# A change to a kernel

A Trainium2 kernel in raw Bass. Each change is traced through the code before it is run; then its result is given, and at the end why.

## The inputs

From the reference program:

~~~python
D_MODEL = 1024
BATCH = 1
SEQ = 512
DEPTH = 1
CHUNK = 64
Q_BLOCK = 128
NORM_EPS = 1e-6
MLA_HEADS = 8
MLA_Q_RANK = 384
MLA_KV_RANK = 256
MLA_NOPE = 64
MLA_ROPE = 32
MLA_QK_DIM = MLA_NOPE + MLA_ROPE
MLA_V = 64
ROPE_THETA = 10000.0
FOX_HEADS = 8
FOX_HEAD_DIM = 64
FOX_WIDTH = FOX_HEADS * FOX_HEAD_DIM
SSM_HEADS = 16
SSM_HEAD_DIM = 64
SSM_INNER = SSM_HEADS * SSM_HEAD_DIM
SSM_GROUPS = 2
SSM_STATE = 128
SSM_CONV = 4
SSM_XBC = SSM_INNER + 2 * SSM_GROUPS * SSM_STATE
D_FF = 2816
FFN_CONV = 3
N_BRANCH = 3
MLA_OUT = MLA_HEADS * MLA_V
MLA_IN = MLA_Q_RANK + MLA_KV_RANK + MLA_ROPE
FOX_IN = 3 * FOX_WIDTH + FOX_HEADS
SSM_IN = SSM_INNER + SSM_XBC + SSM_HEADS
GATE_IN = N_BRANCH * D_MODEL
D_IN = MLA_IN + FOX_IN + SSM_IN + GATE_IN
PLE_DIM = 256
BRANCH_WIDTH = D_MODEL // 2
N_BRANCH_2 = 4
SG_BLOCK = 128
SG_GROUPS = 4
SG_WIDTH = BRANCH_WIDTH
GLA_HEADS = 4
GLA_DK = 64
GLA_DV = BRANCH_WIDTH // GLA_HEADS
GLA_RANK = 16
GLA_TAU = 16.0
ATT_HEADS = 8
ATT_BAND = 9
def setup_inputs(seed=0):
    out = dict(first_inputs(seed))
    for name, value in second_inputs(seed + 1).items():
        if name != "x":
            out[name + "_2"] = value
    return out
def setup_inputs(seed=0):
    import zlib
    import numpy as np
    out = dict(_drawn_inputs(seed))
    spreads = {}
    factors = {'norm_mix_g': 3.041,
     'b_gate': 8.0,
     'mla_q_norm_g': 8.0,
     'mla_kv_norm_g': 8.0,
     'mla_q_gain': 8.0,
     'mla_k_gain': 8.0,
     'fox_q_gain': 8.0,
     'fox_k_gain': 8.0,
     'ssm_conv_b': 22.78,
     'ssm_D': 180.979,
     'ssm_norm_g': 20.242,
     'norm_ffn_g': 3.566,
     'ffn_conv_b': 7.219,
     'sg_ln_g_2': 42.073,
     'sg_ln_b_2': 172.765,
     'gla_b_a_2': 5.881,
     'gla_norm_g_2': 37.459,
     'conv_dw_b_2': 19.132,
     'conv_ln_g_2': 145.233,
     'conv_ln_b_2': 200.0,
     'b_gate_2': 29.6,
     'norm3_g_2': 200.0,
     'b_ple_gate_2': 200.0,
     'norm1_g_2': 2.783,
     'sg_b_2': 29.363,
     'gla_w_a2_2': 3.502,
     'att_rel_bias_2': 24.466,
     'norm2_g_2': 8.0,
     'p_2': 8.0,
     'w_ple_gate_2': 8.0,
     'w_ple_2': 8.0}
    for name, (base, spread) in spreads.items():
        noise = np.random.default_rng([zlib.crc32(name.encode()), seed]).standard_normal(out[name].shape)
        drawn = base * np.exp(spread * noise) if base else spread * noise
        out[name] = __import__('jax').numpy.asarray(drawn.astype(out[name].dtype))
    for name, factor in factors.items():
        out[name] = (out[name] * factor).astype(out[name].dtype)
    return out
~~~

## The kernel

This version passes the check below. Parts that the changes do not touch are left out, as marked.

~~~python
from contextlib import ExitStack
import numpy as np
import concourse.bass as bass
from concourse import mybir
F32 = mybir.dt.float32
F32R = mybir.dt.float32r
I32 = mybir.dt.int32
ALU = mybir.AluOpType
ACT = mybir.ActivationFunctionType
AX = mybir.AxisListType.X
P = 128
EPS = 1e-6
# ... lines 13 to 16 left out
def build(nc, A, out):
    S, DM = A["x"].shape[1:]
# ... lines 19 to 31 left out
    RING = 3
# ... lines 33 to 42 left out
    first, second = ([(n, *x) for x in branch_order(4)] for n in range(2))
# ... lines 44 to 50 left out
    with ExitStack() as ctx:
        def sb(name, shape, dt=F32):
            return ctx.enter_context(nc.sbuf_tensor(name, shape, dt))
        def sem(name):
            return ctx.enter_context(nc.semaphore(name))
# ... lines 56 to 70 left out
        with ExitStack() as again:
            WL = again.enter_context(nc.sbuf_tensor("WL", [P, RING, SLAB], F32R))
        W = sb("W", [P, RING, SLAB])
# ... lines 74 to 133 left out
        def at(off, *shape, area=None):
            n = int(np.prod(shape))
            v = (arena if area is None else area)[:, off:off + n]
            if len(shape) == 1:
                return v
            names = "abcd"[:len(shape)]
            return v.rearrange(f"p ({' '.join(names)}) -> p {' '.join(names)}",
                               **{c: s for c, s in zip(names, shape)})
# ... lines 142 to 161 left out
        ple_added = sem("ple_added")
        sums_turned = sem("sums_turned")
        ple_in = sem("ple_in")
        ple_squared = sem("ple_squared")
        ple_mean = sem("ple_mean")
        out_done = sem("out_done")
        act_chain = sem("act_chain")
        dve_chain = sem("dve_chain")
        pool_chain = sem("pool_chain")
        var_ready = sem("var_ready")
        root_ready = sem("root_ready")
        par_ready = sem("par_ready")
        ssq_ready = sem("ssq_ready")
        square_sums = sem("square_sums")
        head_sums = sem("head_sums")
        squares_in = sem("squares_in")
        xn_ready = sem("xn_ready")
        norm_low = sem("norm_low")
        norm_root = sem("norm_root")
        one_in = sem("one_in")
        diagonals_ready = sem("diagonals_ready")
        gain_in = sem("gain_in")
        mask_ready = sem("mask_ready")
        head_squares = sem("head_squares")
        dve_taps = sem("dve_taps")
        cos_arg = sem("cos_arg")
        cos_done = sem("cos_done")
        rst_ready = sem("rst_ready")
        dt_ready = sem("dt_ready")
        gr_done = sem("gr_done")
        decay_in = sem("decay_in")
        heads_ready = sem("heads_ready")
        probs_ready = sem("probs_ready")
        weights_ready = sem("weights_ready")
        odd_weights_ready = sem("odd_weights_ready")
        sums_inverted = sem("sums_inverted")
        pairs_out = sem("pairs_out")
        soft_ready = sem("soft_ready")
        f_ready = sem("f_ready")
        acc_ready = sem("acc_ready")
        act_ready = sem("act_ready")
        y_split = sem("y_split")
        sum_ready = sem("sum_ready")
        prod_ready = sem("prod_ready")
        merged_ready = sem("merged_ready")
        sgu_out = sem("sgu_out")
        conf_out = sem("conf_out")
        x_ready = sem("x_ready")
        h_ready = sem("h_ready")
        ssm_rows = sem("ssm_rows")
        ssm_exp = sem("ssm_exp")
        decay_ready = sem("decay_ready")
        mix_ready = sem("mix_ready")
        xdt_ready = sem("xdt_ready")
        yc_ready = sem("yc_ready")
        yn_ready = sem("yn_ready")
        rel_in = sem("rel_in")
        rel_tab = sem("rel_tab")
        rel_out = sem("rel_out")
        rel_tiles = sem("rel_tiles")
        load_in = sem("load_in")
        pool_zero = sem("pool_zero")
        gate_bias_ready = sem("gate_bias_ready")
        decay_sums_ready = sem("decay_sums_ready")
        decay_exps_ready = sem("decay_exps_ready")
        decayed_keys_ready = sem("decayed_keys_ready")
        gla_out_ready = sem("gla_out_ready")
        sgu_values_ready = sem("sgu_values_ready")
        sgu_weights_ready = sem("sgu_weights_ready")
        conv_centred = sem("conv_centred")
        conv_squared = sem("conv_squared")
        conv_added = sem("conv_added")
        conv_scaled = sem("conv_scaled")
        conv_root_ready = sem("conv_root_ready")
        xw_ready = sem("xw_ready")
        xd_ready = sem("xd_ready")
        ssm_rs = sem("ssm_rs")
        ple_gates_ready = sem("ple_gates_ready")
        b11_in, b12_in, b21_in, b22_in = sem("b11_in"), sem("b12_in"), sem("b21_in"), sem("b22_in")
        f1_in = [sem(f"f1_in{j}") for j in range(4)]
        t1_made, t2_made, t3_made, t4_made = sem("t1_made"), sem("t2_made"), sem("t3_made"), sem("t4_made")
        part_done = sem("part_done")
        chain_read = sem("chain_read")
        squared = sem("squared")
        s1_made, s2_made, s3_made, s4_made = sem("s1_made"), sem("s2_made"), sem("s3_made"), sem("s4_made")
        form_hi = sem("form_hi")
        a_forms, b_forms, c_forms = sem("a_forms"), sem("b_forms"), sem("c_forms")
        rel_dram = nc.dram_tensor("rel_dram", [HEADS, 640], F32, kind="Internal").ap()
        col = {}
        place = []
        def param(name, ap, n):
            start = place[-1][1] + place[-1][2] if place else 0
            if start // P != (start + n - 1) // P:
                start = (start // P + 1) * P
            place.append((ap, start, n))
            col[name] = start
        def win(c0, c1, name="w_in"):
            return A[name][0, :, c0:c1].rearrange("(k p) n -> p k n", p=P)
        def xn_at(n, t):
            off = XN + t * DM if n not in XN_OF else XN_OF[n][t // 2] + t % 2 * DM
            return at(off, DM)
        def turned(s):
            return s - s % 2 if s // 2 % NT < 2 else s
        def weights(p, s):
            n = (s // 2 % NT + 1) * P
            return p[s // 2 % NT][:, s % 2 * n:s % 2 * n + n]
        def turned_weights(pts, s):
            return weights(pts, s)
        def step_of(tags, step):
            j = step % STEPS
            return tags[step // STEPS], j, j // NT, j % NT
        def by_tile(*places):
            return [v[:, 0:2 * (t + 1) * P] for t, v in enumerate(places)]
        def heads_p():
            q = beside(2112, 1536)
            return by_tile(q[:, 0:256], q[:, 256:768], q[:, 768:1536], at(4608, 1024))
        def heads_pt():
            a, b = at(11840, 768), at(23552, 1792)
            return by_tile(a[:, 0:256], a[:, 256:768], b[:, 0:768], b[:, 768:1792])
        def band_p():
            q = at(18432, 2560)
            return by_tile(q[:, 0:256], q[:, 256:768], q[:, 768:1536], q[:, 1536:2560])
        def band_pt():
            q = at(0, 2560)
            return by_tile(q[:, 0:256], q[:, 256:768], q[:, 768:1536], q[:, 1536:2560])
        def krows(name):
            return A[name].rearrange("l (k p) -> (l k) p", p=P)
        param("mix_g", krows("norm_mix_g"), KT)
        param("b_gate", krows("b_gate"), 3 * KT)
        param("q_g", krows("mla_q_norm_g"), QR // P)
        param("kv_g", krows("mla_kv_norm_g"), KVR // P)
        param("ssm_b", krows("ssm_conv_b"), 12)
        param("ssm_w", A["ssm_conv_w"].rearrange("l t (k p) -> (l t k) p", p=P), 48)
        param("ssm_g", krows("ssm_norm_g"), KT)
        param("ffn_g", krows("norm_ffn_g"), KT)
        param("norm1", krows("norm1_g_2"), KT)
        for j in range(3):
            param(f"ffn_w{j}", A["ffn_conv_w"][:, j, :].rearrange("l (k p) -> (l k) p", p=P), 2 * FT)
        param("ffn_b", krows("ffn_conv_b"), 2 * FT)
        param("gla_g", krows("gla_norm_g_2"), 4)
        param("gla_b", krows("gla_b_a_2"), 2)
        param("dw_b", krows("conv_dw_b_2"), 4)
        param("dw_w", A["conv_dw_w_2"].rearrange("l t (k p) -> (l t k) p", p=P), 31 * 4)
        param("cl_g", krows("conv_ln_g_2"), 4)
        param("cl_b", krows("conv_ln_b_2"), 4)
        param("b_gate2", A["b_gate_2"].rearrange("l n (k p) -> (l n k) p", p=P), 4 * KT)
        param("norm2", krows("norm2_g_2"), KT)
        param("norm3", krows("norm3_g_2"), KT)
        param("mla_qg", A["mla_q_gain"], 1)
        param("mla_kg", A["mla_k_gain"], 1)
        param("fox_qg", A["fox_q_gain"], 1)
        param("fox_kg", A["fox_k_gain"], 1)
        NPAR = (place[-1][1] + place[-1][2] + P - 1) // P
        assert NPAR <= 6, NPAR
        def pcol(name, k, n=1):
            return par[:, col[name] + k:col[name] + k + n]
        HOME, DONE = {}, {}
        slabs = []
        release = []
        stage_slabs = []
        stage_done = []
        XN, JUNK = 16384, 20480
        TAPS = A["conv_dw_w_2"].shape[1]
        FIRST_TAPS = 8
        TAP_ORDER = [(j, c) for cs in ((0, 1), (2, 3)) for j in range(FIRST_TAPS) for c in cs]
        TAP_ORDER += [(j, c) for j in range(FIRST_TAPS, TAPS) for c in range(4)]
        TAPS_SLAB, LAST_TAPS = 10, 10
# ... lines 329 to 332 left out
        def use(eng, name):
            eng.wait_ge(pe_done, DONE[name])
            return ps[HOME[name][0]]
        def freed(ins, name):
            ins.then_inc(bank_free[HOME[name][0]], 1)
        def taken(eng, name):
            eng.wait_ge(bank_free[HOME[name][0]], HOME[name][1] + 1)
# ... lines 340 to 349 left out
        FORM_HI, FORM_LO, RAW_SLOTS, RELU, SQ = 0, 7168, 14336, 22528, 23552
# ... lines 351 to 377 left out
        def _(pe):
# ... lines 379 to 421 left out
            def gemm_t_long(name, full, c0, src, half=0, k0=0, kn=None, between=None):
# ... lines 423 to 425 left out
                for ks in starts:
# ... lines 427 to 430 left out
                    for t in range(NT):
# ... lines 432 to 439 left out
                        elif t == NT - 1:
# ... lines 441 to 961 left out
            def pe_ffn2():
                for c in range(CHUNKS):
                    for j in range(4):
# ... lines 965 to 969 left out
                        if i == 0:
                            gemm_f_by_halves(("f1", i), w, 2)
                            ring[:] = [6, 7, 2, 3]
                        else:
                            gemm_f(("f1", i), w, KT, 0, 2, hn)
# ... lines 975 to 977 left out
            def part_products(c):
                for m, (name, f, group, source, t0, cols) in enumerate(PARTS):
# ... lines 980 to 983 left out
                    for t in range(2):
# ... lines 985 to 989 left out
                        for k in range(PAIRS):
                            if t == 0:
                                forms = a_forms if f == 0 else b_forms if f <= 3 else c_forms
# ... lines 993 to 1234 left out
        def _(act):
# ... lines 1236 to 1286 left out
            def square(t, nth):
                junk = at(JUNK, NT, DM)[:, t, :] if nth != 4 else at(RELU + t % 2 * DM, DM)
                act.activation(junk, X[:, t, :], ACT.Square, accum_out=stat[:, t:t + 1])\
# ... lines 1290 to 1359 left out
            def act_mla():
                cg, sq = split_at(2048, 5, S), at(15360, 5, S)
                taken(act, ("par", 0))
                for i in range(5):
                    b = result(("c", i))
                    act.activation(sq[:, i, :], b[:, :], ACT.Square).then_inc(squares_in, 1)
# ... lines 1366 to 1379 left out
                for t in range(NT):
                    taken(act, ("uq", t, 1))
                    ins = act.activation(sq[:, t], Q[:, t], ACT.Square)
# ... lines 1383 to 1395 left out
                act.activation(at(19456, 3072).rearrange("p (a d) -> p a d", d=DQ),
                               K.rearrange("p t h d -> p (t h) d"), ACT.Square).then_inc(head_squares, 1)
# ... lines 1398 to 1437 left out
            def fox_squares(T):
                Tv = T.rearrange("p t h d -> p (t h) d")[:, :, 0:HD]
                act.activation(beside(2112, 3 * HEADS, HD), Tv[:, 0:3 * HEADS], ACT.Square)
                act.activation(at(6656, HEADS, HD), Tv[:, 3 * HEADS:], ACT.Square).then_inc(head_squares, 1)
# ... lines 1442 to 1445 left out
            def act_ssm():
                SZ = at(8192, NT, DM)
                raw, acc, BC = at(20480, 2, 516), at(21512, 3, S), at(16384, 4, S)
# ... lines 1449 to 1469 left out
                for c in range(12):
# ... lines 1471 to 1473 left out
                    freed(act.activation(raw[:, c % 2, 3:3 + S], b[:, :], ACT.Copy), ("xbc", c))
# ... lines 1475 to 1480 left out
                def decay(i):
# ... lines 1482 to 1485 left out
                    freed(act.activation(M[:, i % 3, :], b[:, :], ACT.Relu, scale=-1.0), ("ai", i // 4, i % 4))
                    taken(act, ("ai", i // 4, i % 4))
                    act.activation(M[:, i % 3, :], M[:, i % 3, :], ACT.Exp, scale=-1.0).then_inc(decay_ready, 1)
                def sum_squares(t):
                    act.wait_ge(x_ready, t + 1)
                    act.activation(SZ[:, t, :], xt[:, t, :], ACT.Square, accum_out=stat[:, t:t + 1])\
# ... lines 1492 to 1566 left out
            def act_ffn1(i0, i1):
                raw, acc, p, hh = at(12288, 2, 2, 516), at(14352, 2, 2, S), at(16400, 2, S), split_at(0, i1 - i0, S)
# ... lines 1569 to 1576 left out
                for i in range(i0, i1 + 2):
                    if i < i1:
                        for c in range(2):
# ... lines 1580 to 1582 left out
                            freed(act.activation(raw[:, i % 2, c, 2:2 + S], b[:, :], ACT.Copy), (("up", i), c))
# ... lines 1584 to 1605 left out
            def act_gla():
# ... lines 1607 to 1617 left out
                act.activation(la, la, ACT.Ln, bias=1.0).then_inc(soft_ready, 1)
                v, r = at(14336, NT, 512), at(12288, NT, 512)
                for t in range(NT):
                    b = result(("gv", t, 0))
                    freed(act.activation(v[:, t, :], b[:, :], ACT.Copy), ("gv", t, 0))
                cum, ke = at(2048, 2, S), at(3072, 2, S)
                act.wait_ge(decay_sums_ready, 1)
                for c in range(2):
                    for j in range(8):
                        act.activation(ke[:, c, j * 64:(j + 1) * 64], cum[:, c, j * 64:(j + 1) * 64], ACT.Exp,
                                       scale=-1.0, bias=cum[:, c, j * 64 + 63:j * 64 + 64])
                act.activation(stat2[:, 8:24], cum[:, :, :].rearrange("p c (j l) -> p (c j) l", l=64)[:, :, 63],
                               ACT.Exp).then_inc(decay_exps_ready, 1)
                qz, kd = at(8192, 4, S), at(10240, 2, S)
                act.wait_ge(pool_zero, 6)
                for c in range(2):
                    b = result(("gqk", 2 + c))
                    freed(act.activation(kd[:, c, :], b[:, :], ACT.Copy), ("gqk", 2 + c))
                act_conv_squares()
                for c in range(2):
                    b = result(("gqk", c))
                    for j in range(2):
                        rs = slice(64 * j, 64 * j + 64)
                        ins = act.activation(qz[rs, 2 * c + j, :], b[rs, :], ACT.Copy, scale=64 ** -0.5)
                    freed(ins, ("gqk", c))
                split(slab_of["gr", 0, 0])
                taken(act, "cvar")
                act.activation(at(11776, S), at(11776, S), ACT.Sqrt).then_inc(conv_root_ready, 1)
                act_conv_out()
                for t in range(NT):
                    split(slab_of["gr", t, 0] + 1)
                    act.wait_ge(gr_done, t + 1)
                    freed(act.activation(r[:, t, :], ps[HOME["gr", t, 0][0]][:, :], ACT.Silu), ("gr", t, 0))
                def squares(t):
                    b = use(act, ("go", t))
                    act.activation(at(10240, NT, 512)[:, t, :], b[:, :], ACT.Square)
                    freed(act.activation(at(22528, NT, 512)[:, t, :], b[:, :], ACT.Copy), ("go", t))
                    root(stat[:, 4 * t:4 * t + 4])
                split(slab_of[("G2", "g", 0, 0), 0] + 1)
                squares(0)
                squares(1)
                gate_out("G2", 0, "g", 0, 0)
                squares(2)
                squares(3)
                gate_out("G2", 0, "g", 0, 1)
                dst = at(2048, 4, S)
                for k in range(4):
                    b = use(act, ("goT", k))
                    freed(act.activation(dst[:, k, :], b[:, :], ACT.Copy, scale=pcol("gla_g", k)), ("goT", k))
            def act_sgu():
                act.dma_start(at(25344, 256)[0:16, :], A["gla_w_a2_2"][0]).then_inc(decay_in, 16)
                act.dma_start(at(12288, 4, P), A["sg_w_2"][0].rearrange("g i j -> i g j")).then_inc(load_in, 16)
                act.dma_start(at(13312, 512), A["sg_ln_g_2"][0].partition_broadcast(P)).then_inc(load_in, 16)
                act.dma_start(at(13824, 512), A["sg_ln_b_2"][0].partition_broadcast(P)).then_inc(load_in, 16)
                act.dma_start(at(14336, 512), A["sg_b_2"][0].rearrange("g i -> (g i)").partition_broadcast(P))\
                    .then_inc(load_in, 16)
                v, u = at(10240, NT, 512), at(8192, 4, S)
                for t in range(NT):
                    b = result(("sv", t, 0))
                    freed(act.activation(v[:, t, :], b[:, :], ACT.Gelu_apprx_tanh), ("sv", t, 0))
                split(slab_of["su", 2])
                root(stat[:, 0:4])
                for c in range(4):
                    b = result(("su", c))
                    freed(act.activation(u[:, c, :], b[:, :], ACT.Gelu_apprx_tanh), ("su", c))
            def act_convin():
                G = at(8192, 4, S)
                for c in range(4):
                    b = result(("cg", c))
                    freed(act.activation(G[:, c, :], b[:, :], ACT.Sigmoid), ("cg", c))
                split(slab_of["ca", 3] + 1)
            def act_conv_squares():
                y, sq = at(CONV, 4, S), at(18432, 4, S)
                for c in range(4):
                    act.wait_ge(conv_centred, c + 1)
                    act.activation(sq[:, c, :], y[:, c, :], ACT.Square).then_inc(conv_squared, 1)
            def act_conv_out():
                y = at(CONV, 4, S)
                for c in range(4):
                    act.wait_ge(conv_scaled, c + 1)
                    act.activation(y[:, c, :], y[:, c, :], ACT.Silu, scale=pcol("cl_g", c),
                                   bias=pcol("cl_b", c)).then_inc(conf_out, 1)
            def act_ffn2():
# ... lines 1701 to 1717 stand in the diff
                def second_tile(i):
                    act.wait_ge(s1_made, i + 1)
                    high(i, 1, 3)
                    act.wait_ge(s4_made, i + 1)
                    high(i, 4, 3)
                for c in range(CHUNKS):
                    for j in range(4):
                        i, n = 4 * c + j, f2_slabs[11 * c + j]
                        if j > 0:
                            relu(i - 1, 1)
                            second_tile(i - 1)
                        relu(i, 0)
                        act.wait_ge(squared, 2 * i + 1)
                        high(i, 0, 1)
                        split(n + 2)
                    n = f2_slabs[11 * c + 4]
                    relu(4 * c + 3, 1)
                    split(n + 2)
                    second_tile(4 * c + 3)
                    for m in range(1, 7 if c < CHUNKS - 1 else 5):
                        split(n + m + 2)
                act.wait_ge(c_forms, CHUNKS * PAIRS)
                act.dma_start(at(24576, NT, 256), A["p_2"][0, 0].rearrange("(t p) d -> p t d", p=P))\
                    .then_inc(ple_in, 16)
            def act_ple():
                act.dma_start(at(2048, DM), A["b_ple_gate_2"][0].partition_broadcast(P)).then_inc(load_in, 16)
                act.dma_start(at(3072, DM), A["final_g_2"].partition_broadcast(P)).then_inc(load_in, 16)
                pt, g, pps = split_at(0, 2, S), at(4096, 2, NT, 512), at(8192, NT, 512)
                wp = slab_of["pp", 0, 0]
                split(wp)
                for k in range(2):
                    b = use(act, ("pT", k))
                    act.activation(pt[:, k, :], b[:, :], ACT.Copy).then_inc(hi_ready, 1)
                for t in range(NT):
                    taken(act, ("pg", t, 0))
                    act.activation(g[:, 0, t, :], g[:, 0, t, :], ACT.Sigmoid).then_inc(ple_gates_ready, 1)
                    if t == 1:
                        split(wp + 1)
                for t in range(NT):
                    b = use(act, ("pp", t, 1))
                    freed(act.activation(pps[:, t, :], b[:, :], ACT.Copy), ("pp", t, 1))
                split(wp + 2)
                for t in range(NT):
                    act.wait_ge(ple_added, t + 1)
                    act.activation(at(JUNK, NT, DM)[:, t, 0:512], X[:, t, 0:512], ACT.Square,
                                   accum_out=stat[:, t:t + 1]).then_inc(ple_squared, 1)
                for t in range(NT):
                    taken(act, ("pg", t, 1))
                    act.activation(g[:, 1, t, :], g[:, 1, t, :], ACT.Sigmoid).then_inc(ple_gates_ready, 1)
                    act.activation(stat2[:, 16 + t:17 + t], ones[:, 0:1], ACT.Sqrt)
                    act.wait_ge(ple_added, NT + t + 1)
                    act.activation(at(JUNK, NT, DM)[:, t, 512:DM], X[:, t, 512:DM], ACT.Square,
                                   accum_out=stat2[:, t:t + 1]).then_inc(ple_squared, 1)
                    act.wait_ge(ple_squared, NT + t + 1)
                    if t == 0:
                        act.wait_ge(ple_mean, 1)
                    act.activation(stat2[:, t:t + 1], stat2[:, t:t + 1], ACT.Sqrt, bias=stat[:, t:t + 1],
                                   scale=1.0 / DM).then_inc(norm_root, 1)
                    if t < NT - 1:
                        act.activation(stat2[:, 24 + t:25 + t], ones[:, 0:1], ACT.Sigmoid)
            program = {
                "init": lambda: (act_init(), act_norm(0, "mix_g")), "mla": act_mla,
                "ssm": act_ssm, "gates1": act_gates1,
                "wout1": lambda: act_norm(1, "ffn_g", "wo1"),
                "ffn1a": lambda: act_ffn1(0, FA),
                "down1a": lambda: act_only_splits("dn1a"), "ffn1b": lambda: act_ffn1(FA, FT),
                "down1b": lambda: act_norm(2, "norm1", "dn1b"), "convin": act_convin, "band": act_band, "sgu": act_sgu,
                "gla": act_gla, "gates2": act_gates2,
                "wout2": lambda: act_norm(3, "norm2", "wo2"),
                "ffn2": lambda: (act_ffn2(), act_norm(4, "norm3", "ffn2")), "ple": act_ple,
            }
            for k, s in enumerate(stages):
                if s in program:
                    program[s]()
                split(stage_slabs[k] + 2)
                boundary(act, scalar_end, k)
        @block.vector
        def _(dve):
            chain = [0]
            roots = [0]
            made = [0]
            highs = [0]
            def split(upto):
                while made[0] < min(upto + 1, len(slabs)):
                    j = made[0]
                    n = slabs[j][0] * slabs[j][1]
                    dve.wait_ge(slab_hi, j + 1)
                    raw, low = W[:, j % RING, :], WL[:, j % RING, :]
                    if j in raw_of:
                        raw, low = raw_slot(raw_of[j])
                        c, what = divmod(f2_slabs.index(j), 11)
                        if what >= 4:
                            sums_of(c, PARTS[what - 4][3])
                    dve.tensor_tensor(low[:, 0:n], raw[:, 0:n], plain(WH[:, j % RING, 0:n]),
                                      ALU.subtract).then_inc(slab_lo, 1)
                    made[0] += 1
            def sums_of(c, source):
                if source == "b11":
                    dve.wait_ge(t2_made, c + 1)
                if source in ("b21", "t2"):
# ... lines 1818 to 2137 left out
            def dve_ssm():
                raw, acc = at(20480, 2, 516), at(21512, 3, S)
# ... lines 2140 to 2183 left out
                for c in range(12):
# ... lines 2185 to 2188 left out
                    y, r = acc[:, c % 3, :], raw[:, c % 2, :]
# ... lines 2190 to 2358 left out
            def dve_ffn1(i0, i1):
                raw, acc, p = at(12288, 2, 2, 516), at(14352, 2, 2, S), at(16400, 2, S)
                hh, hl = split_at(0, i1 - i0, S), split_at((i1 - i0) * S, i1 - i0, S)
                for i in range(i0, i1 + 2):
                    if i < i1:
                        for c in range(2):
                            k = i + c * FT
                            y, r = acc[:, i % 2, c, :], raw[:, i % 2, c, :]
# ... lines 2367 to 2483 left out
                taps(12)
                b = use(dve, "swT")
                freed(dve.tensor_copy(swT, b[:, :].rearrange("p (g i) -> p g i", g=4)), "swT")
                taken(dve, "swT")
                dve.memset(swT[64:P, :, 0:64], 0.0).then_inc(sgu_weights_ready, 1)
                taken(dve, ("sv", NT - 1, 0))
                for t in range(NT):
                    link(dve.bn_stats(bn[:, t, :], v[:, t, :]))
                    link(dve.bn_aggr(mv[:, t, :], bn[:, t, :]))
                link(dve.tensor_copy(stat[:, 0:4], mv[:, :, 1]))
                split(slab_of["su", 2])
                rstd(stat[:, 0:4], 1)
                dve.wait_ge(load_in, 16 * 4)
                for t in range(NT):
                    link(dve.tensor_scalar(v[:, t, :], v[:, t, :], mv[:, t, 0:1], stat[:, t:t + 1],
                                           ALU.subtract, ALU.mult))
                link(dve.tensor_tensor(v, v, bc(g.unsqueeze(1), [P, NT, 512]), ALU.mult))
                dve.tensor_tensor(v, v, bc(bb.unsqueeze(1), [P, NT, 512]), ALU.add).then_inc(sgu_values_ready, 1)
                split(slab_of["su", 3] + 1)
                dst, tmp = at(0, 4, S), at(14848, S)
                copied(("su", 3))
                for k in range(4):
                    b = use(dve, ("mx", k))
                    freed(dve.tensor_tensor(tmp.rearrange("p (t i) -> p t i", t=NT),
                                           b[:, :].rearrange("p (t i) -> p t i", t=NT),
                                           bc(sb_[:, k:k + 1, :], [P, NT, P]), ALU.add), ("mx", k))
                    taken(dve, ("mx", k))
                    dve.tensor_tensor(dst[:, k, :], tmp, u[:, k, :], ALU.mult).then_inc(sgu_out, 1)
                    dve.wait_ge(sgu_out, k + 1)
            def dve_convin():
                G, glu, bias = at(8192, 4, S), at(GLU, 4, 542), at(BIAS, HEADS, 512)
                dve.wait_ge(pool_zero, 4)
                for c in range(4):
                    b = result(("ca", c))
                    taken(dve, ("cg", c))
                    freed(dve.tensor_tensor(glu[:, c, 30:30 + S], b[:, :], G[:, c, :], ALU.mult), ("ca", c))
                    taken(dve, ("ca", c))
                    if c == 1:
                        split(slab_of["cg", 2] + 1)
                        taps(FIRST_TAPS)
                        dve.wait_ge(rel_tiles, 16 * HEADS)
                        dve.wait_ge(mask_ready, 3)
                    for h in range(4 * c - 4, 4 * c) if 1 <= c <= 2 else []:
                        ins = dve.scalar_tensor_tensor(bias[:, h, :], bias[:, h, :], -1.0, mask[:, :],
                                                       ALU.mult, ALU.add)
                    if c == 1:
                        taps(FIRST_TAPS)
                    if c == 2:
                        link(ins)
            def taps(n):
                glu, y = at(GLU, 4, 542), at(CONV, 4, S)
                for _ in range(n):
                    j, c = TAP_ORDER[tapped[0]]
                    w = pcol("dw_w", 4 * j + c)
                    if j == 0:
                        ins = dve.tensor_scalar(y[:, c, :], glu[:, c, 0:S], w, pcol("dw_b", c), ALU.mult, ALU.add)
                    else:
                        dve.wait_ge(dve_taps, TAP_ORDER.index((j - 1, c)) + 1)
                        ins = dve.scalar_tensor_tensor(y[:, c, :], glu[:, c, j:j + S], w, y[:, c, :],
                                                       ALU.mult, ALU.add)
                    ins.then_inc(dve_taps, 1)
                    tapped[0] += 1
            tapped = [0]
            def channel_sum(dst, src, made_ready):
                link(dve.tensor_tensor(dst, src[:, 0, :], src[:, 1, :], ALU.add))
                link(dve.tensor_tensor(dst, dst, src[:, 2, :], ALU.add))
                dve.tensor_tensor(dst, dst, src[:, 3, :], ALU.add).then_inc(made_ready, 1)
            def dve_conv_mean():
                y, mean = at(CONV, 4, S), at(11264, S)
                b = use(dve, "cmean")
                freed(dve.tensor_scalar(mean, b[:, :], 1.0 / 512, None, ALU.mult), "cmean")
                taken(dve, "cmean")
                for c in range(4):
                    dve.tensor_tensor(y[:, c, :], y[:, c, :], mean, ALU.subtract).then_inc(conv_centred, 1)
            def dve_conv_norm():
                y, rs = at(CONV, 4, S), at(11776, S)
                b = use(dve, "cvar")
                freed(dve.tensor_scalar(rs, b[:, :], 1.0 / 512, EPS, ALU.mult, ALU.add), "cvar")
                dve.wait_ge(conv_root_ready, 1)
                link(dve.reciprocal(rs, rs))
                for c in range(4):
                    dve.tensor_tensor(y[:, c, :], y[:, c, :], rs, ALU.mult).then_inc(conv_scaled, 1)
            def dve_ffn2():
                r, raw = at(RELU, 2, S), at(SQ, 8, 256)
                def sum3(c):
                    s = chunk_slots(c)
                    dve.wait_ge(b22_in, 16 * (c + 1))
                    dve.wait_ge(b12_in, 16 * (c + 1))
                    dve.wait_ge(*slab_before(c, "t3"))
                    dve.tensor_tensor(raw_slot(s["t3"])[0], raw_slot(s["b22"])[0], raw_slot(s["b12"])[0], ALU.subtract)\
                        .then_inc(t3_made, 1)
                def sum2(c):
                    s = chunk_slots(c)
                    dve.wait_ge(b11_in, 16 * (c + 1))
                    dve.wait_ge(*slab_before(c, "t2"))
                    dve.wait_ge(t3_made, c + 1)
                    dve.tensor_tensor(raw_slot(s["t2"])[0], raw_slot(s["t3"])[0], raw_slot(s["b11"])[0], ALU.add)\
                        .then_inc(t2_made, 1)
                def sum1(c):
                    s = chunk_slots(c)
                    dve.wait_ge(t2_made, c + 1)
                    dve.tensor_tensor(raw_slot(s["b12"])[0], raw_slot(s["b22"])[0], raw_slot(s["t2"])[0], ALU.subtract)\
                        .then_inc(t1_made, 1)
                def sum4(c):
                    s = chunk_slots(c)
                    dve.wait_ge(b21_in, 16 * (c + 1))
                    dve.wait_ge(*slab_before(c, "t4"))
                    dve.wait_ge(t2_made, c + 1)
# ... lines 2592 to 2597 stand in the diff
                    dve.wait_ge(form_hi, highs2[0])
                    src = raw[:, 1 + first:1 + first + n, :].rearrange("p a b -> p (a b)")
                    dve.tensor_tensor(form(i, first, n, "lo"), src, plain(form(i, first, n, "hi")), ALU.subtract)\
                        .then_inc(made_ready, 1)
                highs2 = [0]
                A21, A11, A12, A22, S1, S2, S3, S4 = [raw[:, q, :] for q in range(8)]
                def first_tile(i):
                    square(i, 0)
                    if i > 0:
                        dve.wait_ge(c_forms, i)
                    dve.tensor_tensor(S3, A11, A21, ALU.subtract).then_inc(s3_made, 1)
                    low(i, 0, 1, a_forms)
                def second_tile(i):
                    square(i, 1)
                    dve.tensor_tensor(S1, A21, A22, ALU.add).then_inc(s1_made, 1)
                    dve.wait_ge(s1_made, i + 1)
                    dve.tensor_tensor(S2, S1, A11, ALU.subtract).then_inc(s2_made, 1)
                    dve.wait_ge(s2_made, i + 1)
                    dve.tensor_tensor(S4, A12, S2, ALU.subtract).then_inc(s4_made, 1)
                    dve.wait_ge(s3_made, i + 1)
                    dve.wait_ge(s4_made, i + 1)
                def add_part(c, m, t):
                    name, f, group, source, t0, cols = PARTS[m]
                    sl = slice(512 * cols, 512 * cols + 512)
                    dve.wait_ge(*part_end(c, name, t))
                    if name in ("P1", "P5") and c > 0:
                        taken(dve, ("dn2", c - 1, "B", t))
                        taken(dve, ("dn2", c - 1, "A", t))
                    elif name not in ("P1", "P5"):
                        dve.wait_ge(chain_read, 8 * c + {"P2": 0, "P6": 2, "P3": 4, "P7": 4, "P4": 6}[name] + t + 1)
                    b = ps[PART_BANKS[group] + t]
                    ins = dve.tensor_tensor(X[:, t0 + t, sl], X[:, t0 + t, sl], b[:, :], ALU.add)
                    if name in ("P2", "P3", "P4"):
                        freed(ins, ("dn2", c, group, t))
                    else:
                        ins.then_inc(chain_read, 1)
                for c in range(CHUNKS):
                    for j in range(4):
                        i, n = 4 * c + j, f2_slabs[11 * c + j]
                        if j > 0:
                            second_tile(i - 1)
                            low(i - 1, 1, 3, b_forms)
                            low(i - 1, 4, 3, c_forms)
                        if j == 3:
                            sum2(c)
                            sum1(c)
                            split(n + 1)
                        first_tile(i)
                        if j < 2:
                            split(n + 2)
                        if j == 2:
                            sum3(c)
                    n = f2_slabs[11 * c + 4]
                    split(n + 1)
                    second_tile(4 * c + 3)
                    low(4 * c + 3, 1, 3, b_forms)
                    sum4(c)
                    split(n + 2)
                    low(4 * c + 3, 4, 3, c_forms)
                    for m in range(7 if c < CHUNKS - 1 else 5):
                        if m > 0:
                            split(n + m + 2)
                        for t in range(2):
                            add_part(c, m, t)
                return add_part
            def dve_ple():
                bias, fg = at(2048, DM), at(3072, DM)
                g, pps, xf = at(4096, 2, NT, 512), at(8192, NT, 512), at(XN, NT, DM)
                th, tl = split_at(0, 2, S), split_at(2 * S, 2, S)
                wp = slab_of["pp", 0, 0]
                split(wp)
                for k in range(2):
                    low_of_product(tl[:, k, :], ("pT", k), 1.0, th[:, k, :])
                dve.wait_ge(load_in, 16 * 6)
                def biased(t, half):
                    b = use(dve, ("pg", t, half))
                    freed(dve.tensor_tensor(g[:, half, t, :], b[:, :], bias[:, half * 512:half * 512 + 512],
                                            ALU.add), ("pg", t, half))
                def added(t, half):
                    sl = slice(half * 512, half * 512 + 512)
                    dve.tensor_tensor(X[:, t, sl], X[:, t, sl], g[:, half, t, :], ALU.add).then_inc(ple_added, 1)
# ... lines 2679 to 2738 left out
~~~

## The check

Each version is built for the chip and then run in the instruction-level simulator with its race detector on. The run must end, and the outputs must be finite and agree with the reference within bounds. A version can fail by a data race, a semaphore race, a deadlock, NaN or inf, wrong values, a read of memory that it has not written, or a refusal by the build. The simulator fills memory that was never written with NaN and refuses most reads of bytes that still belong to an earlier tile.

## Change 1, to the kernel above

~~~diff
--- before.py
+++ after.py
@@ -1701,17 +1701,9 @@
                 r, raw = at(RELU, 2, S), at(SQ, 8, 256)
                 def relu(i, tile):
                     b = use(act, (("f1", i), tile))
+                    if i > 0:
+                        act.wait_ge(squared, 2 * (i - 1) + tile + 1)
                     freed(act.activation(r[:, tile, :], b[:, :], ACT.Relu), (("f1", i), tile))
-                    if i > 0 and tile == 0:
-                        act.wait_ge(s2_made, i)
-                        act.wait_ge(a_forms, i)
-                    elif i > 0:
-                        act.wait_ge(b_forms, i)
-                    taken(act, (("f1", i), tile))
-                    dst = raw[:, 2 * tile:2 * tile + 2, :]
-                    dst = dst[:, ::-1, :] if tile == 0 else dst
-                    act.activation(dst, r[:, tile, :].rearrange("p (a b) -> p a b", a=2), ACT.Square)\
-                        .then_inc(squared, 1)
                 def high(i, first, n):
                     src = raw[:, 1 + first:1 + first + n, :].rearrange("p a b -> p (a b)")
                     act.activation(form(i, first, n, "hi"), src, ACT.Copy).then_inc(form_hi, 1)
@@ -2592,6 +2584,11 @@
                     dve.tensor_tensor(raw_slot(s["t4"])[0], raw_slot(s["b21"])[0], raw_slot(s["t2"])[0], ALU.subtract)\
                         .then_inc(t4_made, 1)
                 def square(i, tile):
+                    taken(dve, (("f1", i), tile))
+                    dst = raw[:, 2 * tile:2 * tile + 2, :]
+                    dst = dst[:, ::-1, :] if tile == 0 else dst
+                    v = r[:, tile, :].rearrange("p (a b) -> p a b", a=2)
+                    dve.tensor_tensor(dst, v, v, ALU.mult).then_inc(squared, 1)
                     dve.wait_ge(squared, 2 * i + tile + 1)
                 def low(i, first, n, made_ready):
                     highs2[0] += 1
~~~

### Trace

1. The diff, hunk by hunk.
   - ACT `relu`: adds `act.wait_ge(squared, 2 * (i - 1) + tile + 1)` for i > 0 before the Relu into `r[:, tile, :]`. It removes the waits on `s2_made`, `a_forms`, `b_forms` and the Relu's own bank count, and removes the `ACT.Square` into `raw` that incremented `squared`.
   - DVE `square`: adds `taken(dve, (("f1", i), tile))` and a `tensor_tensor` multiply `r*r` into `raw[:, 2*tile:2*tile+2, :]`, reversed for tile 0, incrementing `squared`. The wait after it stays.

2. Names and places. `dve_ffn2` opens with `r, raw = at(RELU, 2, S), at(SQ, 8, 256)`, so both names exist there. With S = 512, `r` covers 22528..23552 and `raw` covers 23552..25600, so they do not overlap. `v` is [128, 2, 256], as is `dst`. For tile 0 the reversal puts the first half in slot 1 (A11) and the second in slot 0 (A21), as before. Tile 1 fills A12 and A22.

3. Is the operand form legal? Both inputs are the same SBUF view from partition 0, so no quadrants differ. The output is fp32 in SBUF with a step of -256 in a middle dimension. The Trainium skill's SBUF page describes operands as a start address with step and count per later dimension, and records a VectorE read with a backward step; the removed ACT instruction wrote this same reversed view. Two SBUF inputs may delay GpSimd reads, which affects time only.

4. Does DVE read `r` after it is written? `freed(act.activation(r...))` attaches the bank increment to the Relu, and `taken` waits for `HOME + 1` of the same key `(("f1", i), tile)`. The increment fires at the Relu's completion. The PE cannot have the bank freed further without this use having been freed, so the threshold is this Relu's. Closed by `taken`.

5. Does ACT overwrite `r` too early? DVE increments `squared` in the order (0,0)=1, (0,1)=2, (1,0)=3, and so on.
   - relu(1,0) waits 1, after square(0,0).
   - relu(1,1) waits 2, after square(0,1).
   - relu(5,0) waits 9, which is square(4,0).

   In general 2(i-1)+tile+1 is exactly the previous reader of that half. Only DVE now increments `squared` in the printed code, so the source of each count is unambiguous.

6. What did the removed waits protect in `raw`? For square(i,0), overwriting slots 0 and 1, the old readers are:
   - S3(i-1), S1(i-1) and S2(i-1) on DVE. second_tile(i-1) waits `s1_made`, `s2_made`, `s3_made` and `s4_made` at i, so these are finished.
   - low(i-1,0,1) on DVE, which read slot 1. It precedes S1..S4 in the strict FIFO of VectorE, and the waits on those later instructions' completions follow it.
   - high(i-1,0,1) on ACT. low(i-1,0,1) waited `form_hi` for it; both sides count in the order (0), (1), (4) for each i, so the count matches.

   The removed `s2_made` and `a_forms` waits are thus replaced by DVE's own position and waits.

7. For square(i,1), overwriting slots 2 and 3, the readers are S1(i-1), S4(i-1), low(i-1,1,3) and ACT high(i-1,1,3). low(i-1,1,3) waited `form_hi` for the ACT read. `dve.wait_ge(c_forms, i)` in first_tile(i) then waits on low(i-1,4,3), which is issued after it. S1(i), writing slot 4, is covered by the same wait. The missing `b_forms` wait on ACT leaves no hole.

8. Do the new `raw` values reach their readers? On DVE, `dve.wait_ge(squared, 2 * i + tile + 1)` follows the multiply before S3 or S1. On ACT, high(i,0,1) follows `act.wait_ge(squared, 2 * i + 1)`. high(i,1,3) follows `s1_made`, whose producer was issued after square(i,1) had completed. Closed.

9. Do the removed waits also protect the forms? Chunk c reuses the form space of chunk c-1, so high(4,0,1) may rewrite hi data that low(0,0,1) read. square(4,0) stands after that low on DVE, and ACT waits for 9 first. PE readers of the old forms remain covered through `use` of ("f1", 4), if PE issues the chunk's products first; that order is left out and not altered.

10. Can the new direction of waiting close a cycle? First trip: ACT relu(0,0), waits 1; DVE first_tile(0) needs only that Relu. DVE then waits `form_hi` 1, which ACT supplies next. At j = 1 ACT does relu(0,1) with no wait; DVE square(0,1) takes it, S1..S4 follow, ACT highs follow, and lows follow. Then relu(1,0) waits 1, already met.

11. At j = 3 ACT stops at `squared` 7 until DVE passes sum2, sum1 and split(n+1). That split needs the hi half of slab n+1, and ACT's split at j = 2 reached its own n+2, the same slab if the list is consecutive. sum2's `slab_before` is left out; its slot reuse must already be met without DVE's later splits, since DVE sits there in program order. No printed line requires ACT beyond this point.

12. At the chunk boundary ACT's relu(4,0) is followed by a wait for 9, while DVE must first finish every `add_part(0, m, t)`. Those need PE products and splits through n+8. ACT has run `split(n + m + 2)` up to m = 6, also n+8, before relu(4,0). So the hi halves DVE needs are supplied, and the added stall costs time without a visible cycle.

13. Region ownership at the ends. Earlier norm squares on ACT used 20480..24576 as junk; DVE's first `raw` write follows relu(0,0), which ACT's FIFO places after them. At the end, `act.wait_ge(c_forms, CHUNKS * PAIRS)` precedes both the `p_2` load into 24576 and the norm junk at RELU, so the last DVE reads of `r` and accesses of `raw` are finished.

14. Weighing. Precision is comparable: both paths give an fp32 square. The riskiest new access is DVE's overwrite of slots 0 and 1 in square(i,0), closed by the `form_hi` wait in `low` and the S-chain waits. The residual risk is in omitted slab and PE lines at the j = 3 and chunk-boundary stalls. The forecast is a pass.

Verdict before the run: it passes the check (chance of passing: 87 in 100).

### Result

The version passed the check. It also gave the right result on a Trainium2 chip.

## Why change 1 passed

A near version was refused by the build:

~~~text
AssertionError: scalar_tensor_tensor: in0 and in1 cannot both be in PSUM; an instruction reads at most one non-scalar input from PSUM (copy one to SBUF first)
  line 1926, in dve_norm: add_part = dve_ffn2()
  line 2632, in dve_ffn2: first_tile(i)
  line 2592, in first_tile: square(i, 0)
  line 2581, in square: freed(dve.scalar_tensor_tensor(dst, b, 0.0, b, ALU.max, ALU.mult), (("f1", i), tile))
~~~

From that version to this one (the hunks that bear on the fault; 2 others are left out):

~~~diff
--- before.py
+++ after.py
@@ -1698,5 +1699,10 @@
                                    bias=pcol("cl_b", c)).then_inc(conf_out, 1)
             def act_ffn2():
-                raw = at(SQ, 8, 256)
+                r, raw = at(RELU, 2, S), at(SQ, 8, 256)
+                def relu(i, tile):
+                    b = use(act, (("f1", i), tile))
+                    if i > 0:
+                        act.wait_ge(squared, 2 * (i - 1) + tile + 1)
+                    freed(act.activation(r[:, tile, :], b[:, :], ACT.Relu), (("f1", i), tile))
                 def high(i, first, n):
                     src = raw[:, 1 + first:1 + first + n, :].rearrange("p a b -> p (a b)")
@@ -2548,5 +2557,5 @@
                     dve.tensor_tensor(y[:, c, :], y[:, c, :], rs, ALU.mult).then_inc(conv_scaled, 1)
             def dve_ffn2():
-                raw = at(SQ, 8, 256)
+                r, raw = at(RELU, 2, S), at(SQ, 8, 256)
                 def sum3(c):
                     s = chunk_slots(c)
@@ -2576,9 +2585,10 @@
                         .then_inc(t4_made, 1)
                 def square(i, tile):
-                    b = use(dve, (("f1", i), tile))[:, :].rearrange("p (a b) -> p a b", a=2)
+                    taken(dve, (("f1", i), tile))
                     dst = raw[:, 2 * tile:2 * tile + 2, :]
                     dst = dst[:, ::-1, :] if tile == 0 else dst
-                    freed(dve.scalar_tensor_tensor(dst, b, 0.0, b, ALU.max, ALU.mult), (("f1", i), tile))
-                    taken(dve, (("f1", i), tile))
+                    v = r[:, tile, :].rearrange("p (a b) -> p a b", a=2)
+                    dve.tensor_tensor(dst, v, v, ALU.mult).then_inc(squared, 1)
+                    dve.wait_ge(squared, 2 * i + tile + 1)
                 def low(i, first, n, made_ready):
                     highs2[0] += 1
~~~

The square is the place that could most easily have broken: DVE needs the same value as both inputs of one instruction. The near version took both from the PSUM bank: `dve.scalar_tensor_tensor(dst, b, 0.0, b, ALU.max, ALU.mult)` with `b = use(dve, ...)`. Its message names that call and says in0 and in1 cannot both be in PSUM. The rule comes from the message; the Trainium skill's PSUM page agrees, adding that a second PSUM tensor input is read as zeros without an error. The near version on a chip: not run.

Here ACT is the bank's only reader, `act.activation(r[:, tile, :], b[:, :], ACT.Relu)`, and DVE multiplies `v` by `v`, a view of `r` in SBUF. The extra buffer brings two orders. `taken(dve, (("f1", i), tile))` holds the multiply until the Relu has completed. `act.wait_ge(squared, 2 * (i - 1) + tile + 1)` holds the next Relu into that half until the multiply that read it has completed.

Reuse of `raw` holds without ACT's old waits. `low` waits `form_hi` for ACT's reads, and DVE's waits on the sums and on `c_forms` cover its own reads before the slots are overwritten. The run passed the check, and the chip gave the right result.

The trace in hindsight. The forecast was right. Step 3 decided operand legality ("Both inputs are the same SBUF view"); steps 4 to 7 decided the ordering.

Step 6 is false in "It precedes S1..S4": `first_tile` issues S3 before `low(i, 0, 1, a_forms)`, so that low precedes only S1, S2 and S4. The later waits still cover it.

Step 10 is false in "relu(0,1) with no wait": `use(act, ...)` waits on `pe_done`; only the `squared` wait is absent for i = 0. Its "S1..S4 follow" repeats the slip of step 6: S3 was already issued in `first_tile(0)`, before `square(0, 1)`, so only S1, S2 and S4 follow; the order of the waits is unaffected.

Steps 9, 11 and 12 rested partly on left-out PE, `slab_before` and slab lines; the pass settles that neither stall there deadlocks in this program.

To carry over. When an elementwise step on a PSUM result moves to VectorE, check how many of its tensor inputs lie in PSUM. If an SBUF copy is put between, check both the wait from copy to reader and the wait from reader to the next copy.
